# A change to a kernel

A Trainium2 kernel in Tile for eight cores. Each change is traced through the code before it is run; then its result is given, and at the end why.

## The inputs

From the reference program:

~~~python
D_MODEL = 2048
BATCH = 1
SEQ = 256
DEPTH = 1
HEAD_DIM = 128
ATTN_Q_HEADS = 16
ATTN_KV_HEADS = 4
ATTN_GROUP = ATTN_Q_HEADS // ATTN_KV_HEADS
IDX_HEADS = 16
IDX_DIM = 64
TOPK_MAX = 256
Q_BLOCK = 128
RET_HEADS = 8
RET_QK_DIM = 128
RET_V_DIM = 256
RET_CHUNK = 128
ROPE_BASE = 10000.0
D_FF = 4 * D_MODEL
EPS = 1e-6
ATTN_W = ATTN_Q_HEADS * HEAD_DIM
KV_W = ATTN_KV_HEADS * HEAD_DIM
IDX_Q_W = IDX_HEADS * IDX_DIM
RET_QK_W = RET_HEADS * RET_QK_DIM
RET_V_W = RET_HEADS * RET_V_DIM
IN_SPLITS = (ATTN_W, KV_W, KV_W, IDX_Q_W, IDX_DIM, IDX_HEADS,
             RET_QK_W, RET_QK_W, RET_V_W, RET_V_W, D_MODEL, D_MODEL)
D_IN = ATTN_W + 2 * KV_W + IDX_Q_W + IDX_DIM + IDX_HEADS + 2 * RET_QK_W + 2 * RET_V_W + 2 * D_MODEL
kernel_name = "hybrid_dsa_retention_gated_block"
_drawn_inputs = setup_float32
def setup_float32(seed: int = 0) -> dict:
    key = jax.random.key(0)
    ks = jax.random.split(key, 14)
    def w(k, shape, fan_in):
        return jax.random.normal(k, shape, jnp.float32) * fan_in ** -0.5
    def gain(k, shape):
        return 1.0 + 0.02 * jax.random.normal(k, shape, jnp.float32)
    return {
        "x": jax.random.normal(ks[0], (BATCH, SEQ, D_MODEL), jnp.float32),
        "ln1_g": gain(ks[1], (DEPTH, D_MODEL)),
        "w_in": w(ks[2], (DEPTH, D_MODEL, D_IN), D_MODEL),
        "q_norm_g": gain(ks[3], (DEPTH, HEAD_DIM)),
        "k_norm_g": gain(ks[4], (DEPTH, HEAD_DIM)),
        "ret_gn_g": gain(ks[5], (DEPTH, RET_V_W)),
        "ret_gn_b": 0.02 * jax.random.normal(ks[6], (DEPTH, RET_V_W), jnp.float32),
        "w_up_attn": w(ks[7], (DEPTH, ATTN_W, D_MODEL), ATTN_W),
        "w_up_ret": w(ks[8], (DEPTH, RET_V_W, D_MODEL), RET_V_W),
        "w_out": w(ks[9], (DEPTH, D_MODEL, D_MODEL), D_MODEL),
        "ln2_g": gain(ks[10], (DEPTH, D_MODEL)),
        "w_ff1": w(ks[11], (DEPTH, D_MODEL, D_FF), D_MODEL),
        "w_ff2": w(ks[12], (DEPTH, D_FF, D_MODEL), D_FF),
    }
def setup_float32(seed=0):
    import zlib
    import numpy as np
    out = dict(_drawn_inputs(seed))
    spreads = {}
    factors = {'ln1_g': 2.672,
     'q_norm_g': 8.0,
     'k_norm_g': 8.0,
     'ret_gn_g': 8.0,
     'ret_gn_b': 8.0,
     'ln2_g': 9.87}
    for name, (base, spread) in spreads.items():
        noise = np.random.default_rng([zlib.crc32(name.encode()), seed]).standard_normal(out[name].shape)
        drawn = base * np.exp(spread * noise) if base else spread * noise
        out[name] = __import__('jax').numpy.asarray(drawn.astype(out[name].dtype))
    for name, factor in factors.items():
        out[name] = (out[name] * factor).astype(out[name].dtype)
    return out
def setup_inputs():
    return {k: jnp.asarray(v).astype(jnp.bfloat16) for k, v in setup_float32(0).items()}
~~~

## The kernel

This version passes the check below.

~~~python
import numpy as np
from concourse import bass, mybir
from concourse.replica_groups import get_cc_xor_peer_info
BF = mybir.dt.bfloat16
F32 = mybir.dt.float32
ACTF = mybir.ActivationFunctionType
ALU = mybir.AluOpType
AX = mybir.AxisListType
G8 = [list(range(8))]
D = 2048
EPS = 1e-6
NEG = -1e30
O_AQ, O_AK, O_AV, O_IQ, O_IK, O_IW = 0, 2048, 2560, 3072, 4096, 4160
O_RQ, O_RK, O_RV, O_RG, O_GA, O_GB = 4176, 5200, 6224, 8272, 10320, 12368
SCALE = 128 ** -0.5
def input_shard_spec():
    return {}
def _tables():
    pos = np.arange(256, dtype=np.float64)
    inv = 10000.0 ** (-np.arange(0, 128, 2, dtype=np.float64) / 128)
    ang = pos[:, None] * inv[None]
    cs = np.stack([np.cos(ang), np.sin(ang)], 1)
    dec = np.zeros((8, 128, 2, 2), np.float32)
    for c in range(8):
        for j in range(2):
            lg = np.log(1.0 - 2.0 ** (-5.0 - (c // 2 * 2 + j)))
            d = np.exp(lg * pos) if c % 2 == 0 else np.exp(-lg * pos) * SCALE
            dec[c, :, :, j] = d.reshape(2, 128).T
    ca = np.zeros((8, 32, 256), np.float32)
    for c in range(8):
        for t in range(2):
            for i in range(16):
                ca[c, t * 16 + i] = np.where(np.arange(256) <= t * 128 + 16 * c + i, 0.0, NEG)
    return cs.astype(np.float32), dec, ca
def kernel(tc, ins, outs):
    nc = tc.nc
    V, S, P, T, Y = nc.vector, nc.scalar, nc.gpsimd, nc.tensor, nc.sync
    rot_np, dec_np, ca_np = _tables()
    rot_d = nc.inline_tensor(rot_np, name="rot_tab")
    dec_d = nc.inline_tensor(dec_np, name="dec_tab")
    ca_d = nc.inline_tensor(ca_np, name="ca_tab")
    pid = nc.partition_id()
    c256 = pid * 256
    c128 = pid * 128
    rqo = O_RQ + (pid % 2) * 1024 + (pid // 2) * 256
    kvo = O_AK + (pid % 2) * 512 + (pid // 2) * 128
    x_d = ins["x"][0]
    xv = x_d.rearrange("(t p) d -> p t d", p=128)
    w_in = ins["w_in"][0].rearrange("(k p) n -> p k n", p=128)
    w_ua = ins["w_up_attn"][0].rearrange("(k p) n -> p k n", p=128)
    w_ur = ins["w_up_ret"][0].rearrange("(k p) n -> p k n", p=128)
    w_o = ins["w_out"][0].rearrange("(k p) n -> p k n", p=128)
    w_1 = ins["w_ff1"][0].rearrange("(k p) n -> p k n", p=128)
    w_2 = ins["w_ff2"][0].rearrange("(k p) n -> p k n", p=128)
    out_d = outs[0][0]
    ds = bass.ds
    SYNC = mybir.DependencyInfo(mybir.DependencyClass.Sync, mybir.DependencyReason.DATA)
    hist = []
    def load(out, in_, slow=False, window=2.4, after=None):
        rows = 1
        for d in out.shape[:-1]:
            rows *= d
        run = out.shape[-1] * 2
        cost = rows * run / 333e3 * (2 if run < 512 else 1) + 0.02
        i = Y.dma_start(out, in_, allow_slow_non_contiguous=slow)
        if after is not None:
            tc.add_manual_dep(i.ins, after.ins.name, SYNC, reason="urgent exchange first")
        acc = 0.0
        for j in range(len(hist) - 1, -1, -1):
            if acc >= window:
                tc.add_manual_dep(i.ins, hist[j][0].ins.name, SYNC, reason="bounded loads in flight")
                break
            acc += hist[j][1]
        hist.append((i, cost))
    def ts(out, in0, s1, s2, op0, op1):
        return V.tensor_scalar(out, in0, s1, s2, op0, op1)
    def mul(out, in0, s1):
        return V.tensor_scalar(out, in0, s1, 0.0, ALU.mult, ALU.add)
    with (
        tc.sbuf_pool(name="cst", bufs=1) as cp,
        tc.sbuf_pool(name="agb", bufs=1) as ap,
        tc.sbuf_pool(name="wk", bufs=2) as wk,
        tc.sbuf_pool(name="wgt", bufs=1) as wp,
        tc.psum_pool(name="pm", bufs=4) as pm,
        tc.psum_pool(name="pt", bufs=2) as pt,
        tc.psum_pool(name="pa", bufs=2) as pa,
        tc.manual_schedule(engines={mybir.EngineType.PE, mybir.EngineType.SP, mybir.EngineType.Activation, mybir.EngineType.DVE, mybir.EngineType.Pool}),
    ):
        g1r = cp.tile([16, 128], BF, name="g1r")
        S.dma_start(g1r[:], ins["ln1_g"][0].rearrange("(k p) -> k p", p=128))
        e_b = ap.tile([128, 2, 256], BF, name="e_b")
        e_r = ap.tile([128, 8, 2, 256], BF, name="e_r", tag="e_ro")
        e_a = ap.tile([128, 8, 2, 256], BF, name="e_a")
        e_m = [ap.tile([128, 2, 8, 128], BF, name=f"e_m{h}") for h in range(2)]
        e_x = [ap.tile([128, 2, 8, 128], BF, name=f"e_x{h}") for h in range(2)]
        e_s = ap.tile([128, 8, 2], F32, name="e_s")
        e_ik = ap.tile([128, 8, 2, 32], BF, name="e_ik")
        rqk = ap.tile([128, 3, 2, 128], BF, name="rqk")
        kv = ap.tile([128, 2, 2, 128], BF, name="kv")
        e_iw = ap.tile([16, 8, 32], F32, name="e_iw")
        e_sc = ap.tile([128, 384], F32, name="e_sc", tag="e_sc")
        sc = ap.tile([128, 384], F32, name="sc")
        cc_cm = tc.collective(
            replica_groups=G8,
            shared_outs=[e_ik[:], e_iw[:], e_sc[:], e_b[:], kv[:], rqk[:]],
            sems=6)
        cc = cc_cm.__enter__()
        sem_i = [0]
        def send(dst, src, **kw):
            sm_ = cc.sems[sem_i[0]]
            sem_i[0] += 1
            n = cc.remote_dma_broadcast_einops(dst, src, remote_sem=sm_, **kw)
            cc.wait_inc(sm_, n, acquire=[dst])
        wz = wk.tile([128, 1024], BF, name="wz", tag="junk", bufs=1)
        V.memset(wz[:, 0:640], 0.0)
        pwz = pm.tile([128, 512], F32, name="pwz", tag="pm")
        for _ in range(5):
            T.matmul(pwz[:], wz[:, 0:128], wz[:, 128:640], start=True, stop=True)
        idb = cp.tile([128, 128], BF, name="idb")
        P.memset(idb[:], 0.0)
        P.affine_select(out=idb[:], in_=idb[:], compare_op=ALU.not_equal, fill=1.0, base=0, pattern=[[-1, 128]], channel_multiplier=1)
        ones = cp.tile([128, 128], F32, name="ones")
        V.memset(ones[:], 1.0)
        idf = cp.tile([128, 128], F32, name="idf")
        V.tensor_copy(idf[:], idb[:])
        m3 = cp.tile([128, 384], F32, name="m3")
        V.memset(m3[:], 1.0)
        for o in (0, 256):
            P.affine_select(out=m3[:, o:o + 128], in_=m3[:, o:o + 128], compare_op=ALU.is_ge, fill=0.0, base=0, pattern=[[1, 128]], channel_multiplier=-1)
        sel = cp.tile([128, 2, 32], F32, name="sel")
        V.memset(sel[:], 0.0)
        for t in range(2):
            V.reduce_sum(sel[:, t, t * 16:t * 16 + 16], idf[:].rearrange("p (r i) -> p i r", i=16), axis=AX.X)
        oner = cp.tile([1, 128], BF, name="oner")
        V.memset(oner[:], 1.0)
        onesb = cp.tile([128, 1], BF, name="onesb")
        V.memset(onesb[:], 1.0)
        mh6 = cp.tile([128, 2, 3], F32, name="mh6")
        V.memset(mh6[:], -0.5)
        mh = mh6[:, 0]
        par3 = cp.tile([128, 3], F32, name="par3")
        V.memset(par3[:], 1.0)
        V.memset(par3[:, 1:2], 0.0)
        par = cp.tile([128, 2], F32, name="par")
        warm = cp.tile([128, 1], F32, name="warm")
        S.activation(warm[:], mh6[:, 0, 0:1], ACTF.Tanh)
        xt = wp.tile([128, 2, D], BF, name="xt", tag="sE")
        for q in range(4):
            load(xt[:, :, q * 512:(q + 1) * 512], xv[:, :, q * 512:(q + 1) * 512])
        wi = wp.tile([128, 16, 128], BF, name="wi", tag="sW")
        wab_ = wp.tile([128, 7424], BF, name="wa", tag="sB")
        wa = wab_[:, 0:6144].rearrange("p (k n) -> p k n", k=16)
        wik = wab_[:, 6144:7424].rearrange("p (k n) -> p k n", k=16)
        for w, j in ((wi, 0), (wi, 1), (wik, 0), (wik, 1), (wi, 2), (wik, 2), (wi, 3), (wik, 3)):
            ks = slice(j * 4, j * 4 + 4)
            load(w[:, ks], w_in[:, ks, ds(O_IQ + c128, 128)] if w is wi else w_in[:, ks, O_IK:O_IK + 80])
        ca = cp.tile([32, 256], F32, name="ca")
        rows = cp.tile([1, 256], BF, name="rows")
        for j in range(2):
            P.dma_start(rows[:, j * 128:128 + j * 128], ins[("q_norm_g", "k_norm_g")[j]][0].unsqueeze(0))
        g2row = wk.tile([1, 256], BF, name="g2row", tag="f256", bufs=6)
        P.tensor_copy(par[:], par3[:, ds(pid % 2, 2)])
        P.dma_start(g2row[:], ins["ln2_g"][0][ds(c256, 256)].unsqueeze(0))
        gains = cp.tile([128, 768], BF, name="gains")
        gn = gains[:, 0:512].rearrange("p (a f) -> p a f", a=2)
        for j in range(4):
            ks = slice(j * 4, j * 4 + 4)
            load(wa[:, ks, 0:256], w_in[:, ks, ds(O_AQ + c256, 256)])
        for j in range(4):
            ks = slice(j * 4, j * 4 + 4)
            load(wa[:, ks, 256:384], w_in[:, ks, ds(kvo, 128)])
        load(ca[:], ca_d[ds(pid, 1)].rearrange("o p s -> (o p) s"))
        wr = wp.tile([128, 16, 512], BF, name="wr", tag="sA")
        rot = cp.tile([128, 2, 2, 64], F32, name="rot")
        def load_wr(j, after=None):
            ks = slice(j * 4, j * 4 + 4)
            load(wr[:, ks, 0:256], w_in[:, ks, ds(rqo, 256)], after=after)
            load(wr[:, ks, 256:512], w_in[:, ks, ds(O_RV + c256, 256)], after=after)
        load_wr(0)
        load_wr(1)
        dec = cp.tile([128, 2, 2], F32, name="dec")
        load(dec[:].rearrange("p a b -> p (a b)"), dec_d[ds(pid, 1)].rearrange("o p a b -> p (o a b)"))
        wab = wp.tile([128, 16, 2, 256], BF, name="wab", tag="sC")
        def load_wab(g, j, after=None):
            ks = slice(j * 8, j * 8 + 8)
            load(wab[:, ks, g], w_in[:, ks, ds((O_GA, O_GB)[g] + c256, 256)], after=after)
        g1f = cp.tile([128, 16], F32, name="g1f")
        hx = [wp.tile([128, 2, 256], BF, name=f"hx{k}") for k in range(16)]
        hh = [hx[k][:, 0] for k in range(16)]
        hl = [hx[k][:, 1] for k in range(16)]
        xo = cp.tile([128, 2, 256], BF, name="xo", tag="c1a")
        P.tensor_copy(xo[:], xt[:, :, ds(c256, 256)])
        for kk, pool, tag in [((0,), pt, "pt"), ((1,), pt, "pt"), ((2, 3), pa, "pa"), ((4, 5), pm, "pm"), ((6, 7), pm, "pm"), ((8, 9), pm, "pm"),
                              ((10, 11), pa, "pa"), ((12, 13), pm, "pm"), ((14, 15), pt, "pt")]:
            ptx = pool.tile([128, 2, 256], BF, name="ptx", tag=tag)
            for k in kk:
                for t in range(2):
                    T.transpose(ptx[:, k % 2, t * 128:(t + 1) * 128], xt[:, t, k * 128:(k + 1) * 128], idb[:])
            if kk == (0,):
                ptg = pa.tile([128, 16], BF, name="ptg", tag="pa")
                T.transpose(ptg[:], g1r[:], idb[0:16, 0:16])
                V.tensor_copy(g1f[:], ptg[:])
            for k in kk:
                if k in (5, 9, 13):
                    xg = wk.tile([128, 256], F32, name="xg", tag="f256", bufs=6)
                    S.activation(xg[:], ptx[:, k % 2], ACTF.Copy, scale=g1f[:, k:k + 1])
                    P.tensor_copy(hh[k], xg[:])
                    P.tensor_tensor(hl[k], xg[:], hh[k], ALU.subtract)
                else:
                    S.activation(hh[k], ptx[:, k % 2], ACTF.Copy, scale=g1f[:, k:k + 1])
            for k in kk:
                if k not in (5, 9, 13):
                    V.scalar_tensor_tensor(hl[k], ptx[:, k % 2], g1f[:, k:k + 1], hh[k], ALU.mult, ALU.subtract)
        class Proj:
            def __init__(self, w, n, lo=0, ps=None):
                self.ps = ps or [pm.tile([128, 512], F32, name="ps", tag="pm") for _ in range(2)]
                self.w, self.n, self.lo = w, n, lo
                self.todo = [(hh, k) for k in range(16)]
                self.i = 0
            def run(self, cnt):
                for _ in range(cnt):
                    src, k = self.todo[self.i]
                    for t in range(2):
                        T.matmul(self.ps[t][:, self.lo:self.lo + self.n], src[k][:, t * 128:(t + 1) * 128], self.w[:, k, self.lo:self.lo + self.n],
                                 start=(self.i == 0), stop=(self.i == len(self.todo) - 1))
                    self.i += 1
        ms = cp.tile([128, 2, 2], F32, name="ms")
        bst = cp.tile([128, 2, 6], F32, name="bst")
        def square(t, j):
            junk = wk.tile([128, 1024], BF, name="junk", tag="junk", bufs=1)
            S.activation(junk[:], xt[:, t, j * 1024:(j + 1) * 1024], ACTF.Square, scale=float(D) ** -0.5, accum_out=ms[:, t, j:j + 1])
        square(0, 0)
        square(0, 1)
        pi = pt.tile([128, 256], F32, name="pi", tag="pt")
        pik = pa.tile([80, 2, 32], F32, name="pik", tag="pa")
        def g1(src, j):
            for k in range(j * 4, j * 4 + 4):
                T.matmul(pi[:], wi[:, k], src[k], start=(src is hh and k == 0), stop=(src is hl and k == 15))
        def pik_run(j):
            for k in range(j * 4, j * 4 + 4):
                T.matmul(pik[:], wik[:, k], hx[k][:, :, ds(pid * 32, 32)], start=(k == 0), stop=(k == 15))
        g1(hh, 0)
        g1(hl, 0)
        g1(hh, 1)
        pik_run(0)
        g1(hl, 1)
        pik_run(1)
        ptx2 = pm.tile([128, 2, 256], BF, name="ptx2", tag="pm")
        for f in range(2):
            for t in range(2):
                T.transpose(ptx2[:, f, t * 128:(t + 1) * 128], xo[:, t, f * 128:(f + 1) * 128], idb[:])
        g1(hh, 2)
        g1(hl, 2)
        pik_run(2)
        g1(hh, 3)
        pqk = pm.tile([128, 258], F32, name="pqk", tag="pm")
        T.matmul(pqk[:, 0:256], oner[:], rows[:, 0:256], start=True, stop=True)
        for j in range(2):
            T.matmul(pqk[:, 256 + j:257 + j], g2row[:, j * 128:(j + 1) * 128], oner[:, 0:1], start=True, stop=True)
        pik_run(3)
        ikf = cp.tile([128, 32], F32, name="ikf")
        ikm = cp.tile([128, 2, 32], BF, name="ikm")
        iwm = cp.tile([16, 32], F32, name="iwm")
        V.bn_stats(bst[:, 0], xt[:, 1, 1024:1536])
        V.reduce_sum(iwm[:], pik[64:80].rearrange("p s t -> p t s"), axis=AX.X)
        send(e_iw[:], iwm[:], repeat="R p t -> S p R t")
        for o in (0, 64):
            V.reduce_sum(ikf[o:o + 64], pik[0:64].rearrange("p s t -> p t s"), axis=AX.X)
        V.tensor_copy(ikm[:, 0], ikf[:])
        V.tensor_tensor(ikm[:, 1], ikf[:], ikm[:, 0], ALU.subtract)
        send(e_ik[:], ikm[:], repeat="R p s t -> S p R s t")
        g1(hl, 3)
        iqs = [cp.tile([128, 256], BF, name="iq0", tag="c1b"), wk.tile([128, 256], BF, name="iq1", tag="f256", bufs=6)]
        hp = [slice(0, 64), slice(64, 128)]
        for h in range(2):
            S.activation(iqs[h][hp[h]], pi[hp[h]], ACTF.Copy)
        xoT = cp.tile([128, 2, 256], F32, name="xoT")
        S.activation(xoT[:], ptx2[:], ACTF.Copy)
        S.activation(gains[:, 512:768], pqk[:, 0:256], ACTF.Copy)
        g2f = cp.tile([128, 2], F32, name="g2f")
        S.activation(g2f[:], pqk[:, 256:258], ACTF.Copy)
        square(1, 0)
        for h in range(2):
            V.tensor_tensor(iqs[h][hp[1 - h]], pi[hp[h]], iqs[h][hp[h]], ALU.subtract)
        V.bn_stats(bst[:, 1], xt[:, 1, 1536:2048])
        g4 = Proj(wa, 256)
        g4.run(6)
        iwt = cp.tile([128, 2, 2], F32, name="iwt")
        piw = pt.tile([128, 32], F32, name="piw", tag="pt")
        for t in range(2):
            T.transpose(piw[:, t * 16:(t + 1) * 16], e_iw[:, t * 4:(t + 1) * 4].rearrange("p r t -> p (r t)"), idf[0:16, 0:16])
        for t in range(2):
            S.activation(iwt[:, t], piw[:, ds(pid * 2 + t * 16, 2)], ACTF.Copy)
        bag = cp.tile([128, 2], F32, name="bag")
        V.bn_aggr(bag[:], bst[:])
        V.scalar_tensor_tensor(bag[:, 1:2], bag[:, 0:1], bag[:, 0:1], bag[:, 1:2], ALU.mult, ALU.add)
        mul(ms[:, 1, 1:2], bag[:, 1:2], 0.5)
        mse = cp.tile([128, 2], F32, name="mse")
        V.scalar_tensor_tensor(mse[:], ms[:, :, 0], EPS, ms[:, :, 1], ALU.add, ALU.add)
        r = cp.tile([128, 2], F32, name="r")
        P.tensor_tensor(r[:], mse[:], mh[:, 0:2], ALU.pow)
        kgs = cp.tile([128, 128], F32, name="kgs")
        g4.run(3)
        for t in range(2):
            n = 128 * (t + 1)
            sct = sc[:, t * 128:t * 128 + n]
            if t == 1:
                g4.run(3)
                rh = cp.tile([128, 2], F32, name="rh")
                mul(rh[:], r[:], 0.5)
                rhb = cp.tile([128, 2, 2], BF, name="rhb")
                V.tensor_copy(rhb[:, 0], rh[:])
                V.tensor_tensor(rhb[:, 1], rh[:], rhb[:, 0], ALU.subtract)
            for h in range(2):
                pl = pa.tile([128, 512], F32, name="pl", tag="pa")
                qs = iqs[h][:, t * 128:(t + 1) * 128]
                for b in range(2):
                    T.matmul(pl[:, 0:n], qs, e_ik[:, 0:t * 4 + 4, b], start=(b == 0), stop=(b == 1))
                if h == 0:
                    ts(sct, pl[:, 0:n], 0.0, iwt[:, t, 0:1], ALU.max, ALU.mult)
                else:
                    tmp = wk.tile([128, 256], F32, name="stmp", tag="f256", bufs=6)
                    ts(tmp[:, 0:n], pl[:, 0:n], 0.0, iwt[:, t, 1:2], ALU.max, ALU.mult)
                    hold_s = V.tensor_tensor(sct, sct, tmp[:, 0:n], ALU.add)
        send(e_sc[:], sc[:], rearrange="R (S i) f -> S (R i) f")
        load_wr(2, hold_s)
        load_wr(3, hold_s)
        load(rot[:], rot_d.rearrange("(t p) a d -> p t a d", p=128))
        wg = wp.tile([128, 16, 256], BF, name="wg", tag="sD")
        for j in range(2):
            load(wg[:, j * 8:(j + 1) * 8], w_in[:, j * 8:(j + 1) * 8, ds(O_RG + c256, 256)])
        g4.run(4)
        rnp = cp.tile([128, 2], F32, name="rnp")
        rbc = cp.tile([128, 256], F32, name="rbc", tag="c1b")
        prb = pa.tile([128, 512], F32, name="prb", tag="pa")
        for t in range(2):
            for i in range(2):
                T.matmul(prb[:, t * 128:(t + 1) * 128], rhb[:, i, t:t + 1].to_broadcast([128, 128]), idb[:], start=(i == 0), stop=(i == 1))
        V.tensor_copy(rbc[:], prb[:, 0:256])
        V.tensor_tensor(kgs[:], gains[:, 512:640], gains[:, 640:768], ALU.mult)
        ts(kgs[:], kgs[:], par[:, 0:1], par[:, 1:2], ALU.mult, ALU.add)
        epr = cp.tile([128, 2, 3], F32, name="epr")
        for t in range(2):
            mul(epr[:, t], mse[:, t:t + 1].to_broadcast([128, 3]), EPS)
        mul(rnp[:], r[:], par[:, 1:2])
        gk = Proj(wa, 128, 256, g4.ps)
        gk.run(16)
        psa = g4.ps
        aqk = cp.tile([128, 2, 2, 128], BF, name="aqk")
        s3 = cp.tile([128, 2, 3], F32, name="s3")
        rn = cp.tile([128, 2, 3], F32, name="rn")
        for t in range(2):
            sq = wk.tile([128, 3, 128], BF, name="sq", tag="sq", bufs=1)
            for h in (0, 1, 2):
                S.activation(sq[:, h], psa[t][:, h * 128:(h + 1) * 128], ACTF.Square, scale=128 ** -0.5, accum_out=s3[:, t, h:h + 1])
        g2 = Proj(wr, 512)
        g2.run(2)
        psw = pa.tile([32, 256], F32, name="psw", tag="pa")
        T.matmul(psw[:], sel[:, 1], e_sc[:, 128:384], start=True, stop=False)
        T.matmul(psw[:, 0:128], sel[:, 0], e_sc[:, 0:128], start=False, stop=True)
        work = cp.tile([32, 256], F32, name="work", tag="c1c")
        bsel = cp.tile([32, 256], BF, name="bsel")
        V.tensor_tensor(work[:], psw[:], rbc[0:32, :], ALU.mult)
        V.tensor_tensor(work[:], work[:], ca[:], ALU.add)
        m8 = cp.tile([32, 8], F32, name="m8")
        def topk(n):
            for _ in range(n):
                V.max(m8[:], work[:])
                V.match_replace(work[:], m8[:], work[:], -3e38)
        topk(2)
        V.tensor_tensor(rn[:], s3[:], epr[:], ALU.add)
        P.tensor_tensor(rn[:], rn[:], mh6[:], ALU.pow)
        topk(2)
        V.scalar_tensor_tensor(rn[:, :, 2], rn[:, :, 2], par[:, 0:1], rnp[:], ALU.mult, ALU.add)
        for t in range(2):
            hold_k = V.scalar_tensor_tensor(kv[:, ds(pid % 2, 1), t].rearrange("p o d -> p (o d)"), psa[t][:, 256:384], rn[:, t, 2:3], kgs[:], ALU.mult, ALU.mult)
            for h in range(2):
                S.activation(aqk[:, t, h], psa[t][:, h * 128:(h + 1) * 128], ACTF.Copy, scale=rn[:, t, h:h + 1])
        sm_ = cc.sems[sem_i[0]]
        sem_i[0] += 1
        for arm in tc.SwitchCoreId([mybir.EngineType.Pool]):
            peer = get_cc_xor_peer_info(arm.logical, 1, node_id_4=arm.node_id_4)
            half = kv[:, arm.logical % 2]
            cc.remote_dma(half, half, remote_sem=sm_, pid=peer.peer_pid, routing_id=peer.peer_routing_id, dma_engine_mask=peer.peer_dma_mask)
        cc.wait_inc(sm_, 16, acquire=[kv[:]])
        topk(4)
        bt = wk.tile([32, 256], F32, name="bt", tag="f256", bufs=6)
        hold_c = ts(bt[:], work[:], -2e38, NEG, ALU.is_gt, ALU.mult)
        hold_b = V.tensor_tensor(bsel[:], bt[:], ca[:], ALU.add)
        send(e_b[:], bsel[:], repeat="R (t i) f -> S (R i) t f", sizes={"t": 2})
        def load_k(w, d, c0, after, *parts):
            for a, b in parts:
                load(w[:, a:b], d[:, a:b, ds(c0, 256)], after=after)
        for j in range(2):
            load(gains[:, j * 256:(j + 1) * 256], ins[("ret_gn_g", "ret_gn_b")[j]][0][ds(c256, 256)].unsqueeze(0).to_broadcast([128, 256]))
        load_k(wab[:, :, 0], w_in, O_GA + c256, None, (0, 4), (4, 8))
        load_k(wab[:, :, 0], w_in, O_GA + c256, hold_k, (8, 12), (12, 16))
        load_k(wab[:, :, 1], w_in, O_GB + c256, hold_k, (0, 4), (4, 8), (8, 10))
        load_k(wab[:, :, 1], w_in, O_GB + c256, hold_b, (10, 16))
        wur = wp.tile([128, 16, 256], BF, name="wur", tag="sU")
        wua = wp.tile([128, 16, 256], BF, name="wua", tag="sV")
        wo = wp.tile([128, 16, 256], BF, name="wo")
        load_k(wua, w_ua, c256, hold_b, (0, 3))
        g2.run(12)
        aT = cp.tile([128, 3, 256], BF, name="aT")
        pta = pt.tile([128, 4, 128], BF, name="pta", tag="pt")
        for h in range(2):
            for t in range(2):
                T.transpose(pta[:, h * 2 + t], aqk[:, t, h], idb[:])
        S.activation(aT[:, 0:2], pta[:].rearrange("p (h t) d -> p h (t d)", h=2), ACTF.Copy)
        pr = cp.tile([128, 2, 2, 256], BF, name="pr", tag="c2b")
        pe = wk.tile([128, 2, 2, 256], BF, name="pe", tag="junk", bufs=1)
        def score(t):
            n = 128 * (t + 1)
            pss = pa.tile([128, 2, 256], F32, name="pss", tag="pa")
            for h in range(2):
                T.matmul(pss[:, h, 0:n], aT[:, h, t * 128:(t + 1) * 128], aT[:, 2, 0:n], start=True, stop=False)
                T.matmul(pss[:, h, 0:n], idb[:], e_b[:, t, 0:n], start=False, stop=True)
            mx = wk.tile([128, 2], F32, name="mx", tag="mx")
            V.reduce_max(mx[:], pss[:, :, 0:n], axis=AX.X)
            nm = wk.tile([128, 2], F32, name="nm", tag="nm")
            mul(nm[:], mx[:], -SCALE)
            ls = wk.tile([128, 2], F32, name="ls", tag="ls")
            for h in range(2):
                S.activation(pe[:, t, h, 0:n], pss[:, h, 0:n], ACTF.Exp, bias=nm[:, h:h + 1], scale=SCALE, accum_out=ls[:, h:h + 1])
            return ls
        def normal(t, ls):
            n = 128 * (t + 1)
            rl = wk.tile([128, 2], F32, name="rl", tag="rl")
            V.reciprocal(rl[:], ls[:])
            for h in range(2):
                mul(pr[:, h, t, 0:n], pe[:, t, h, 0:n], rl[:, h:h + 1])
        g2.run(2)
        psr = g2.ps
        rv = cp.tile([128, 2, 256], BF, name="rv")
        def rotary(t):
            t1 = wk.tile([128, 2, 2, 64], F32, name="rt1", tag="f256", bufs=6)
            t2 = wk.tile([128, 2, 2, 64], F32, name="rt2", tag="f256", bufs=6)
            rs = wk.tile([128, 2], F32, name="rs", tag="rs")
            mul(rs[:], dec[:, t], r[:, t:t + 1])
            if t == 0:
                xin = psr[t][:, 0:256].rearrange("p (q h d) -> p q h d", q=2, h=2)
                for q in range(2):
                    for i, o in ((0, t1), (1, t2)):
                        V.scalar_tensor_tensor(o[:, q], xin[:, q], rs[:, q:q + 1], rot[:, t, i].unsqueeze(1).to_broadcast([128, 2, 64]), ALU.mult, ALU.mult)
            else:
                xs = wk.tile([128, 2, 2, 64], F32, name="xs", tag="f256", bufs=6)
                for q in range(2):
                    S.activation(xs[:, q].rearrange("p h d -> p (h d)"), psr[t][:, q * 128:(q + 1) * 128], ACTF.Copy, scale=rs[:, q:q + 1])
                tabs = [rot[:, t, i].unsqueeze(1).unsqueeze(1).to_broadcast([128, 2, 2, 64]) for i in range(2)]
                P.tensor_tensor(t1[:], xs[:], tabs[0], ALU.mult)
                P.tensor_tensor(t2[:], xs[:], tabs[1], ALU.mult)
            return t1, t2
        def combine(t, t1, t2):
            V.tensor_tensor(rqk[:, 0:3:2, t, 0:64], t1[:, :, 0], t2[:, :, 1], ALU.subtract)
            return V.tensor_tensor(rqk[:, 0:3:2, t, 64:128], t1[:, :, 1], t2[:, :, 0], ALU.add)
        r1 = rotary(1)
        combine(0, *rotary(0))
        hold_z = combine(1, *r1)
        sm2 = cc.sems[sem_i[0]]
        sem_i[0] += 1
        for arm in tc.SwitchCoreId([mybir.EngineType.Pool]):
            peer = get_cc_xor_peer_info(arm.logical, 1, node_id_4=arm.node_id_4)
            cc.remote_dma(rqk[:, 1], rqk[:, 2 - arm.logical % 2 * 2], remote_sem=sm2, pid=peer.peer_pid, routing_id=peer.peer_routing_id, dma_engine_mask=peer.peer_dma_mask)
        cc.wait_inc(sm2, 16, acquire=[rqk[:]])
        load_k(wua, w_ua, c256, hold_z, (3, 7), (7, 11), (11, 16))
        load_k(wur, w_ur, c256, hold_z, (0, 7), (7, 13))
        e_f = wp.tile([128, 3, 8, 128], BF, name="e_f", tag="sW")
        e_f3 = ap.tile([128, 8, 128], BF, name="e_f3", tag="e_sc")
        e_f3f = e_f3[:].rearrange("p r f -> p (r f)")
        e_fs = [e_f[:, 0], e_f[:, 1], e_f[:, 2]] + [e_f3f[:, a:b].rearrange("p (r f) -> p r f", r=8) for a, b in ((0, 704), (704, 1024))]
        cc_cm.__exit__(None, None, None)
        cc2_cm = tc.collective(replica_groups=G8, shared_outs=[e_r[:], e_a[:], e_m[0][:], e_m[1][:], e_x[0][:], e_x[1][:], e_s[:], e_f[:], e_f3[:]], sems=21)
        cc = cc2_cm.__enter__()
        sem_i[0] = 0
        av = kv[:, 1]
        g3 = Proj(wg, 256)
        ug = cp.tile([128, 2, 2, 256], F32, name="ug")
        class Gate:
            def __init__(self, g, ct):
                self.g, self.ct, self.k = g, ct, 0
            def run(self, cnt):
                g, ct = self.g, self.ct
                if self.k == 0:
                    self.pg = pm.tile([128, 256], F32, name="pg", tag="pm")
                for _ in range(cnt):
                    k = self.k
                    T.matmul(self.pg[:], wab[:, k, g, ct * 128:(ct + 1) * 128], hh[k], start=(k == 0), stop=(k == 15))
                    self.k += 1
            def done(self):
                self.run(16 - self.k)
                tg = wk.tile([128, 256], F32, name="tg", tag="f256", bufs=6)
                V.tensor_tensor(tg[:], self.pg[:], rbc[:], ALU.mult)
                S.activation(ug[:, self.g, self.ct], tg[:], ACTF.Tanh)
        ga0, ga1, gb0, gb1 = [Gate(g, ct) for g in range(2) for ct in range(2)]
        g3.run(10)
        ptk = pt.tile([128, 256], BF, name="ptk", tag="pt")
        for t in range(2):
            T.transpose(ptk[:, t * 128:(t + 1) * 128], kv[:, 0, t], idb[:])
        S.activation(aT[:, 2], ptk[:], ACTF.Copy)
        g3.run(6)
        for t in range(2):
            S.activation(rv[:, t], psr[t][:, 256:512], ACTF.Copy, scale=r[:, t:t + 1])
        ga0.run(3)
        ls0 = score(0)
        ls1 = score(1)
        normal(0, ls0)
        normal(1, ls1)
        w1 = [wp.tile([128, 2, 16, 256], BF, name=f"w1_{j}", tag="s" + "BA"[j]) for j in range(2)]
        def load_w1(c, after=None, qs=(0, 1, 2, 3)):
            for q in qs:
                ks = slice(q * 4, q * 4 + 4)
                load(w1[c // 2][:, c % 2, ks], w_1[:, ks, ds(pid * 1024 + c * 256, 256)], after=after)
        def load_w1s(src, a, b, after):
            w1v = w_1.rearrange("p (r s) n -> p s r n", s=2)
            load(w1[0][:, 0, src * 8 + a:src * 8 + b], w1v[:, src, a:b, ds(pid * 1024, 256)], after=after)
        w2 = [None] * 4
        def load_w2(j, after):
            w2[j] = wp.tile([128, 2, 2048], BF, name=f"w2_{j}", tag="s" + "DEUV"[j])
            for q in range(2):
                load(w2[j][:, q], w_2[:, ds(pid * 8 + j * 2 + q, 1)].rearrange("p o n -> p (o n)"), after=after)
        pTt = cp.tile([128, 2, 3, 128], BF, name="pTt")
        oaT = cp.tile([128, 2, 256], BF, name="oaT")
        us = [wk.tile([128, 256], F32, name=f"u{t}", tag="f256", bufs=6) for t in range(2)]
        sgg = cp.tile([128, 2, 256], F32, name="sgg", tag="c2a")
        sgb = cp.tile([128, 2, 256], F32, name="sgb", tag="c2d")
        def silu_b(t):
            P.tensor_tensor(sgb[:, t], us[t][:], gn[:, 1], ALU.mult)
        def silu_a(t):
            S.activation(us[t][:], g3.ps[t][:, 0:256], ACTF.Tanh, scale=rh[:, t:t + 1])
        def silu_v(t):
            ts(us[t][:], us[t][:], 1.0, rh[:, t:t + 1], ALU.add, ALU.mult)
            V.tensor_tensor(us[t][:], us[t][:], g3.ps[t][:, 0:256], ALU.mult)
            P.tensor_tensor(sgg[:, t], us[t][:], gn[:, 0], ALU.mult)
        ga0.run(8)
        ptr = pt.tile([128, 2, 2, 128], BF, name="ptr", tag="pt")
        for q in range(2):
            for t in range(2):
                T.transpose(ptr[:, q, t], rqk[:, ds(pid % 2 + q, 1), t].rearrange("p o d -> p (o d)"), idb[:])
        rT = cp.tile([128, 2, 256], BF, name="rT")
        S.activation(rT[:], ptr[:].rearrange("p q t d -> p q (t d)"), ACTF.Copy)
        silu_a(0)
        ga0.run(5)
        ga1.run(5)
        pin = pa.tile([128, 512], F32, name="pin", tag="pa")
        T.matmul(pin[:, 0:256], rT[:, 1, 0:128], rT[:, 0, 0:256], start=True, stop=True)
        T.matmul(pin[:, 256:384], rT[:, 1, 128:256], rT[:, 0, 128:256], start=True, stop=True)
        inn = cp.tile([128, 384], BF, name="inn")
        V.tensor_tensor(inn[:], pin[:, 0:384], m3[:], ALU.mult)
        for h in range(2):
            ptp = pt.tile([128, 3, 128], BF, name="ptp", tag="pt")
            T.transpose(ptp[:, 0], pr[:, h, 0, 0:128], idb[:])
            T.transpose(ptp[:, 1], pr[:, h, 1, 0:128], idb[:])
            T.transpose(ptp[:, 2], pr[:, h, 1, 128:256], idb[:])
            S.activation(pTt[:, h], ptp[:], ACTF.Copy)
        silu_a(1)
        silu_v(0)
        silu_b(0)
        ga1.run(3)
        py = pa.tile([128, 2, 256], F32, name="py", tag="pa")
        T.matmul(py[:, 0], inn[:, 0:128], rv[:, 0], start=True, stop=True)
        T.matmul(py[:, 1], inn[:, 128:256], rv[:, 0], start=True, stop=False)
        T.matmul(py[:, 1], inn[:, 256:384], rv[:, 1], start=False, stop=True)
        ga1.run(1)
        po = pa.tile([128, 2, 256], F32, name="po", tag="pa")
        for h in range(2):
            T.matmul(po[:, h, 0:128], av[:, 0], pTt[:, h, 0], start=True, stop=True)
            T.matmul(po[:, h, 128:256], av[:, 0], pTt[:, h, 1], start=True, stop=False)
            T.matmul(po[:, h, 128:256], av[:, 1], pTt[:, h, 2], start=False, stop=True)
        hold_a = S.activation(oaT[:], po[:], ACTF.Copy)
        silu_v(1)
        send(e_a[:], oaT[:], repeat="R p f t -> S p R f t")
        silu_b(1)
        load_k(wur, w_ur, c256, hold_a, (13, 16))
        load_k(wo, w_o, c256, hold_a, (0, 3))
        orb = cp.tile([128, 2, 256], BF, name="orb")
        mv = cp.tile([128, 2, 2], F32, name="mv")
        rsd = cp.tile([128, 2], F32, name="rsd")
        for t in range(2):
            st = wk.tile([128, 6], F32, name="st", tag="st")
            V.bn_stats(st[:], py[:, t])
            V.bn_aggr(mv[:, t], st[:])
        ts(rsd[:], mv[:, :, 1], EPS, 0.0, ALU.add, ALU.add)
        P.tensor_tensor(rsd[:], rsd[:], mh[:, 0:2], ALU.pow)
        yns = []
        for t in range(2):
            yn = wk.tile([128, 256], F32, name="yn", tag="f256", bufs=6)
            V.scalar_tensor_tensor(yn[:], py[:, t], mv[:, t, 0:1], sgg[:, t], ALU.subtract, ALU.mult)
            yns.append(yn)
        for t in range(2):
            V.scalar_tensor_tensor(orb[:, t], yns[t][:], rsd[:, t:t + 1], sgb[:, t], ALU.mult, ALU.add)
        ga0.done()
        ga1.done()
        gb0.run(16)
        gb1.run(8)
        pto = pt.tile([128, 2, 256], BF, name="pto", tag="pt")
        for f in range(2):
            for t in range(2):
                T.transpose(pto[:, f, t * 128:(t + 1) * 128], orb[:, t, f * 128:(f + 1) * 128], idb[:])
        orT = cp.tile([128, 2, 256], BF, name="orT")
        hold_r = V.tensor_copy(orT[:], pto[:])
        send(e_r[:], orT[:], repeat="R p f t -> S p R f t")
        gb0.done()
        gb1.done()
        load_k(wo, w_o, c256, hold_r, (3, 10), (10, 16))
        g2h = cp.tile([128, 2], F32, name="g2h")
        mul(g2h[:], g2f[:], 0.5)
        xgT = cp.tile([128, 2, 256], F32, name="xgT")
        for ct in range(2):
            mul(xgT[:, ct], xoT[:, ct], g2f[:, ct:ct + 1])
        mT = [cp.tile([128, 2, 128], BF, name=f"mT{h}") for h in range(2)]
        hs = [slice(0, 128), slice(128, 256)]
        pus = [pm.tile([128, 2, 128], F32, name="pu", tag="pm") for _ in range(2)]
        m1s = [wk.tile([128, 2, 128], F32, name="m1", tag="m1") for _ in range(2)]
        def up(s, out, h, ct):
            w, e = ((wur, e_r), (wua, e_a))[s]
            for k in range(16):
                T.matmul(out, w[:, k, ct * 128:(ct + 1) * 128], e[:, k // 2, k % 2, hs[h]], start=(k == 0), stop=(k == 15))
        for h in range(2):
            for ct in range(2):
                up(1, pus[h][:, ct], h, ct)
            V.scalar_tensor_tensor(m1s[h][:], ug[:, 0, :, hs[h]], 1.0, pus[h][:], ALU.add, ALU.mult)
        hold_m, hold_x = {}, {}
        for h in range(2):
            for ct in range(2):
                pu = pa.tile([128, 128], F32, name="pur", tag="pa")
                up(0, pu[:], h, ct)
                m2 = wk.tile([128, 128], F32, name="m2", tag="f256", bufs=6)
                V.scalar_tensor_tensor(m2[:], ug[:, 1, ct, hs[h]], 1.0, pu[:], ALU.add, ALU.mult)
                hold_m[h, ct] = V.tensor_tensor(mT[h][:, ct], m1s[h][:, ct], m2[:], ALU.add)
                send(e_m[h][:, ct], mT[h][:, ct], repeat="R p t -> S p R t")
        load_w1s(0, 0, 4, hold_r)
        load_w1s(0, 4, 8, hold_r)
        load_w1s(1, 0, 2, hold_m[0, 0])
        load_w1s(1, 2, 4, hold_m[0, 1])
        load_w1s(1, 4, 8, hold_m[1, 1])
        x2T = cp.tile([128, 2, 256], BF, name="x2T", tag="c2a")
        x2g = [cp.tile([128, 2, 128], BF, name=f"x2g{h}") for h in range(2)]
        for h in range(2):
            pxs = [pm.tile([128, 128], F32, name="px", tag="pm") for _ in range(2)]
            for src in range(2):
                for ct in range(2):
                    px = pxs[ct]
                    for r_ in range(8):
                        T.matmul(px[:], wo[:, r_ * 2 + src, ct * 128:(ct + 1) * 128], e_m[h][:, src, r_], start=(src == 0 and r_ == 0), stop=(src == 1 and r_ == 7))
            for ct in range(2):
                hold_x[h, ct] = V.scalar_tensor_tensor(x2g[h][:, ct], pxs[ct][:], g2h[:, ct:ct + 1], xgT[:, ct, hs[h]], ALU.mult, ALU.add)
                send(e_x[h][:, ct], x2g[h][:, ct], repeat="R p t -> S p R t")
            for ct in range(2):
                V.scalar_tensor_tensor(x2T[:, ct, hs[h]], pxs[ct][:], 0.5, xoT[:, ct, hs[h]], ALU.mult, ALU.add)
        load_w1(1, hold_x[0, 1], (0,))
        load_w1(1, hold_x[1, 1], (1, 2, 3))
        for a, b in ((0, 2), (2, 4)):
            load(w1[1][:, 0, a:b], w_1[:, a:b, ds(pid * 1024 + 512, 256)], after=hold_x[1, 1])
        load_w1(2, hold_x[1, 1], (1, 2, 3))
        load_w1(3)
        for j in range(4):
            load_w2(j, None)
        x2q = cp.tile([128, 2, 256], BF, name="x2q", tag="c1a")
        S.activation(x2q[:], x2T[:], ACTF.Square, scale=float(D) ** -0.5)
        hT = [cp.tile([128, 8, 128], BF, name=f"hT{h}", tag="c2" + "ed"[h]) for h in range(2)]
        def ff1(h, c, between=None):
            early = c == 0 or (c == 1 and h == 0)
            if early:
                pfs = [pm.tile([128, 128], F32, name="pf", tag="pm") for _ in range(2)]
                pfs = [p_[:] for p_ in pfs]
            else:
                pf = pm.tile([128, 2, 128], F32, name="pf", tag="pm")
                pfs = [pf[:, ct] for ct in range(2)]
            if c == 0:
                order = [(ct, src, r_) for src in range(2) for g in range(2) for ct in range(2) for r_ in range(g * 4, g * 4 + 4)]
            elif early:
                order = [(ct, src, r_) for g in range(4) for ct in range(2) for r_ in range(g * 2, g * 2 + 2) for src in range(2)]
            else:
                order = [(ct, src, r_) for ct in range(2) for r_ in range(8) for src in range(2)]
            for i, (ct, src, r_) in enumerate(order):
                if i == 16 and between is not None:
                    between()
                T.matmul(pfs[ct], w1[c // 2][:, c % 2, src * 8 + r_ if c == 0 else r_ * 2 + src, ct * 128:(ct + 1) * 128], e_x[h][:, src, r_],
                         start=(src == 0 and r_ == 0), stop=(src == 1 and r_ == 7))
            rl_ = wk.tile([128, 2, 128], F32, name="rl_", tag="rl_")
            if early:
                for ct in range(2):
                    S.activation(rl_[:, ct], pfs[ct], ACTF.Relu)
            else:
                S.activation(rl_[:], pf[:], ACTF.Relu)
            V.tensor_tensor(hT[h][:, c * 2:(c + 1) * 2], rl_[:], rl_[:], ALU.mult)
        def ff1_both(c):
            pfs = {(h, ct): (pm, pa)[h].tile([128, 128], F32, name="pf", tag=("pm", "pa")[h]) for h in range(2) for ct in range(2)}
            for r_ in range(8):
                for h in range(2):
                    for ct in range(2):
                        for src in range(2):
                            T.matmul(pfs[h, ct][:], w1[c // 2][:, c % 2, r_ * 2 + src, ct * 128:(ct + 1) * 128], e_x[h][:, src, r_],
                                     start=(src == 0 and r_ == 0), stop=(src == 1 and r_ == 7))
            for h in range(2):
                rl_ = wk.tile([128, 2, 128], F32, name="rl_", tag="rl_")
                for ct in range(2):
                    S.activation(rl_[:, ct], pfs[h, ct][:], ACTF.Relu)
                V.tensor_tensor(hT[h][:, c * 2:(c + 1) * 2], rl_[:], rl_[:], ALU.mult)
        x2k = cp.tile([128, 2, 256], F32, name="x2k", tag="c2b")
        def token_major():
            pxk = pt.tile([128, 2, 256], BF, name="pxk", tag="pt")
            for t in range(2):
                for ct in range(2):
                    T.transpose(pxk[:, t, ct * 128:(ct + 1) * 128], x2T[:, ct, hs[t]], idb[:])
            V.tensor_copy(x2k[:], pxk[:])
        ff1(0, 0, token_major)
        pss2 = pa.tile([128, 512], F32, name="pss2", tag="pa")
        for t in range(2):
            for ct in range(2):
                T.matmul(pss2[:, t:t + 1], x2q[:, ct, hs[t]], onesb[:], start=(ct == 0), stop=(ct == 1))
        ssb = cp.tile([128, 2], F32, name="ssb")
        V.tensor_copy(ssb[:], pss2[:, 0:2])
        send(e_s[:], ssb[:], repeat="R p t -> S p R t")
        ff1(1, 0)
        ff1(0, 1)
        s2 = cp.tile([128, 2], F32, name="s2")
        V.reduce_sum(s2[:], e_s[:].rearrange("p r t -> p t r"), axis=AX.X)
        r2 = cp.tile([128, 2], F32, name="r2")
        ts(s2[:], s2[:], EPS, 0.0, ALU.add, ALU.add)
        V.reciprocal(r2[:], s2[:])
        ff1(1, 1)
        ff1_both(2)
        ff1(0, 3)
        ff1(1, 3)
        fT = wp.tile([128, 4, 1024], BF, name="fT", tag="sC")
        obs = [cp.tile([128, 256], BF, name=f"ob{t}") for t in range(2)]
        eos = [e_m[t][:].rearrange("p a b c -> p (a b c)").rearrange("p (r f) -> p r f", r=8) for t in range(2)]
        chunks = [(0, 0, 128), (0, 128, 128), (1, 0, 128), (1, 128, 88), (1, 216, 40)]
        fTs = [fT[:, c].rearrange("p (s f) -> p s f", s=8) for c in range(3)] + [fT[:, 3, a:b].rearrange("p (s f) -> p s f", s=8) for a, b in ((0, 704), (704, 1024))]
        class Part:
            def __init__(self, group, pool=None):
                c, g0, gn_ = self.group = group
                self.k = 0
                if pool is None:
                    self.pz = pm.tile([128, gn_, chunks[c][2]], F32, name="pz", tag="pm")
                else:
                    self.pz = pool.tile([128, gn_, chunks[c][2]], F32, name="pz", tag="pa")
            def run(self, cnt):
                c, g0, gn_ = self.group
                t, lo, n = chunks[c]
                for _ in range(cnt):
                    k = self.k
                    w = w2[k // 2][:, k % 2].rearrange("p (s f) -> p s f", s=8)
                    T.matmul(self.pz[:], hT[t][:, k], w[:, g0:g0 + gn_, lo:lo + n], start=(k == 0), stop=(k == 7))
                    self.k += 1
            def evac(self, e="a"):
                c, g0, gn_ = self.group
                if e == "a":
                    return S.activation(fTs[c][:, g0:g0 + gn_], self.pz[:], ACTF.Copy)
                return V.tensor_copy(fTs[c][:, g0:g0 + gn_], self.pz[:])
        def swap(c):
            send(e_fs[c], fTs[c], rearrange="R p s f -> s p R f")
        last_mm = [None]
        def total(c):
            t, lo, n = chunks[c]
            if c < 3:
                pq = wk.tile([128, 128], F32, name="pq", tag="dg")
                V.reduce_sum(pq[:, 0:n], e_fs[c].rearrange("p r f -> p f r"), axis=AX.X)
            else:
                pq = pa.tile([128, 128], F32, name="pq", tag="pa")
                for k in range(8):
                    last_mm[0] = T.matmul(pq[:, 0:n], idb[:], e_fs[c][:, k], start=(k == 0), stop=(k == 7))
            V.scalar_tensor_tensor(obs[t][:, lo:lo + n], pq[:, 0:n], r2[:, t:t + 1], x2k[:, t, lo:lo + n], ALU.mult, ALU.add)
        def store(t, lo, n):
            send(eos[t][:, :, lo:lo + n], obs[t][:, lo:lo + n], repeat="R p f -> S p R f")
        def final(t, a, b, after=None):
            i = Y.dma_start(out_d[t * 128 + a:t * 128 + b, :], eos[t][a:b].rearrange("p r f -> p (r f)"))
            if after is not None:
                tc.add_manual_dep(i.ins, after.ins.name, SYNC, reason="exchanges first")
        firsts = [Part(g) for g in [(0, 0, 4), (0, 4, 4), (1, 0, 4), (1, 4, 4)]]
        for _ in range(7):
            for p_ in firsts:
                p_.run(1)
        nxt = Part((2, 0, 4), pa)
        nxt.run(2)
        for p_, e in zip(firsts, "avav"):
            p_.run(1)
            p_.evac(e)
        swap(0)
        swap(1)
        nxt.run(6)
        nxt.evac()
        p_ = Part((2, 4, 4))
        p_.run(8)
        p_.evac()
        total(0)
        store(0, 0, 128)
        swap(2)
        total(1)
        store(0, 128, 128)
        final(0, 0, 32)
        for g in [(3, 0, 4), (3, 4, 4)]:
            p_ = Part(g)
            p_.run(8)
            p_.evac()
        swap(3)
        total(2)
        for g in [(4, 0, 4), (4, 4, 4)]:
            p_ = Part(g)
            p_.run(8)
            p_.evac()
        swap(4)
        store(1, 0, 128)
        total(3)
        store(1, 128, 88)
        total(4)
        store(1, 216, 40)
        final(0, 32, 128, last_mm[0])
        final(1, 0, 128)
        cc2_cm.__exit__(None, None, None)
~~~

## The check

Each version is built for the chip and then run in the instruction-level simulator with its race detector on. The run must end, and the outputs must be finite and agree with the reference within bounds. A version can fail by a data race, a semaphore race, a deadlock, NaN or inf, wrong values, a read of memory that it has not written, or a refusal by the build. The simulator fills memory that was never written with NaN and refuses most reads of bytes that still belong to an earlier tile. Tile gives a tile its slot at its first write; tiles of one tag take their slots in the order in which the code first writes them, while other ready work may be reordered; a deadlock over slots is found when the kernel is built.

## Change 1, to the kernel above

~~~diff
--- before.py
+++ after.py
@@ -698,14 +698,13 @@
                 for ct in range(2):
                     S.activation(rl_[:, ct], pfs[h, ct][:], ACTF.Relu)
                 V.tensor_tensor(hT[h][:, c * 2:(c + 1) * 2], rl_[:], rl_[:], ALU.mult)
-        x2k = cp.tile([128, 2, 256], F32, name="x2k", tag="c2b")
-        def token_major():
-            pxk = pt.tile([128, 2, 256], BF, name="pxk", tag="pt")
-            for t in range(2):
-                for ct in range(2):
-                    T.transpose(pxk[:, t, ct * 128:(ct + 1) * 128], x2T[:, ct, hs[t]], idb[:])
-            V.tensor_copy(x2k[:], pxk[:])
-        ff1(0, 0, token_major)
+        x2ks = [None, None]
+        def token_major(t):
+            pxk = pt.tile([128, 256], BF, name="pxk", tag="pt")
+            for ct in range(2):
+                T.transpose(pxk[:, ct * 128:(ct + 1) * 128], x2T[:, ct, hs[t]], idb[:])
+            x2ks[t] = pxk
+        ff1(0, 0, lambda: token_major(0))
         pss2 = pa.tile([128, 512], F32, name="pss2", tag="pa")
         for t in range(2):
             for ct in range(2):
@@ -762,7 +761,7 @@
                 pq = pa.tile([128, 128], F32, name="pq", tag="pa")
                 for k in range(8):
                     last_mm[0] = T.matmul(pq[:, 0:n], idb[:], e_fs[c][:, k], start=(k == 0), stop=(k == 7))
-            V.scalar_tensor_tensor(obs[t][:, lo:lo + n], pq[:, 0:n], r2[:, t:t + 1], x2k[:, t, lo:lo + n], ALU.mult, ALU.add)
+            V.scalar_tensor_tensor(obs[t][:, lo:lo + n], pq[:, 0:n], r2[:, t:t + 1], x2ks[t][:, lo:lo + n], ALU.mult, ALU.add)
         def store(t, lo, n):
             send(eos[t][:, :, lo:lo + n], obs[t][:, lo:lo + n], repeat="R p f -> S p R f")
         def final(t, a, b, after=None):
@@ -796,11 +795,12 @@
             p_.run(8)
             p_.evac()
         swap(3)
-        total(2)
         for g in [(4, 0, 4), (4, 4, 4)]:
             p_ = Part(g)
             p_.run(8)
             p_.evac()
+        token_major(1)
+        total(2)
         swap(4)
         store(1, 0, 128)
         total(3)
~~~

### Trace

1. The diff, hunk by hunk.
 - Hunk 1 drops the SBUF tile `x2k` (F32 `[128, 2, 256]`, tag "c2b") and the copy `V.tensor_copy(x2k[:], pxk[:])`. `token_major(t)` now makes one PSUM tile per `t`, BF `[128, 256]`, pool `pt`, tag "pt", and keeps it in `x2ks[t]`. Only `token_major(0)` runs inside `ff1(0, 0, ...)`.
 - Hunk 2: in `total`, the in1 operand `x2k[:, t, lo:lo + n]` becomes `x2ks[t][:, lo:lo + n]`.
 - Hunk 3: `total(2)` moves below the group-4 parts, after a new `token_major(1)` and before `swap(4)`.

2. Is each `x2ks[t]` set before it is read? `chunks = [(0, 0, 128), (0, 128, 128), (1, 0, 128), (1, 128, 88), (1, 216, 40)]`. `total(0)` and `total(1)` use t=0, set inside `ff1(0, 0)`: with c=0 the order list has 2*2*2*4 = 32 entries, so `i == 16` is reached and `between()` runs. `total(2)`, `total(3)` and `total(4)` use t=1, and `token_major(1)` stands just above `total(2)`. Python never indexes None. The column ranges are 0:128, 128:256 for t=0 and 0:128, 128:216, 216:256 for t=1, all inside 256. Both halves of each tile are written by the two transposes (`ct` 0 and 1), so every byte read has a writer.

3. Is the transpose source still alive for the late call? `x2T` has tag "c2a", shared with `sgg`; `sgg` comes first, and no tile after `x2T` uses "c2a". Its four pieces are written by the `V.scalar_tensor_tensor(x2T[:, ct, hs[h]], ...)` lines in the `x2g` loop, before `ff1`. `x2q` is a separate tile. `idb` has its own slot. The late transpose reads valid data.

4. Do the "pt" slots allow two tiles held for long? The pool has `bufs=2`. The last users in code order are `ptp` (h=0), `ptp` (h=1), `pto`, then the two `pxk`. The first `pxk` needs the slot of `ptp` h=1, released after `S.activation(pTt[:, h], ptp[:], ...)`. The second needs the slot of `pto`, released after `hold_r = V.tensor_copy(orT[:], pto[:])`. Neither release waits on a later instruction. After `token_major(0)` nothing but `token_major(1)` asks for "pt": `pss2`, `pz` and `pq` use `pa` or `pm`. So holding `x2ks[0]` through `total(1)` and `x2ks[1]` through `total(4)` starves nobody. No slot deadlock.

5. Banks: `pm` 4 + `pt` 2 + `pa` 2 = 8, all of PSUM. The new tile is 256 * 2 = 512 bytes per partition and still takes one bank. `x2ks[0]` and `x2ks[1]` lie in different banks, so the PE transposes of t=1 do not share a bank with the Vector reads of t=0; Vector reads of `x2ks[1]` wait for its transposes through Tile's tracking. A transpose of 2-byte elements needs unit step and even, 4-byte-aligned runs; these runs are 128 elements starting at bytes 0 and 256. Clean.

6. Dtype and values. The old copy turned BF PSUM to F32 SBUF, which is exact. A direct Vector read of BF from PSUM is allowed at element-aligned addresses; starts 0, 128 and 216 elements are bytes 0, 256 and 432. The numbers entering the add are the same.

7. Order of the exchanges after the move. Before: `swap(3)`, `total(2)`, group-4 parts, `swap(4)`, `store(1, 0, 128)`. Now: `swap(3)`, parts, `token_major(1)`, `total(2)`, `swap(4)`, `store(1, 0, 128)`. `total` contains no `send`, so the numbering of `cc.sems` is unchanged. The sends of the second collective are `e_a` 1, `e_r` 1, `e_m` 4, `e_x` 4, `e_s` 1, swaps 5, stores 5 = 21, equal to `sems=21`. `store(1, 0, 128)` still follows the write of `obs[1][:, 0:128]`.

8. Can the moved `total(2)` make a cycle across cores? It needs `e_fs[2]`, filled by `swap(2)`, which each core issues before its group-3 parts. The parts of group 4 evacuate with `S.activation` (default "a"), not on Vector, so `total(2)` holds up no evacuation. The new transposes on PE need only `x2T`, `idb` and a free "pt" slot. `swap(4)` needs only `fTs[4]`. No cycle.

9. Operand legality of `total` per chunk. The instruction is `V.scalar_tensor_tensor(obs[t]..., pq[:, 0:n], r2[:, t:t + 1], x2ks[t][:, lo:lo + n], ALU.mult, ALU.add)`.
 - c = 0, 1, 2: `pq = wk.tile(...)`, tag "dg", is SBUF. Tensor inputs are one SBUF and one PSUM; `r2` is a `[P, 1]` scalar. Legal.
 - c = 3, 4: `pq = pa.tile([128, 128], F32, name="pq", tag="pa")` is PSUM, filled by eight matmuls against `idb`. In1 is `x2ks[1]`, also PSUM. Both tensor inputs are now in PSUM.

10. Is the double PSUM input in step 9 harmless? The Trainium skill's PSUM page states that a VectorE instruction may take at most one tensor input from PSUM, and that with two the chip reads the second as zeros and raises no error. Pointer scalars are not counted, but `x2ks[1]` is a full tensor operand of 88 and then 40 columns, so the exemption does not cover it. With the old line in1 was `x2k`, SBUF, so the rule was kept; the change breaks it at `total(3)` and `total(4)`.

11. What would follow if the instruction were let through as the chip takes it? For tokens 128 to 255, columns 128 to 255 of every core's 256-column share, the residual term would be zero. `obs[1]` would hold only the scaled feed-forward sum. That is finite but wrong: the residual carries `x`, of unit spread, plus the block's first half. Nothing later restores it, since `store(1, 128, 88)` and `store(1, 216, 40)` ship these bytes directly.

12. Is any other operand of the kernel affected? The other readers of the removed tile are none: `x2k` appeared only in `token_major` and `total`. Tag "c2b" now has just `pr`, which frees space. `V.bn_stats`, the `V.tensor_tensor` evacuations and the rotary reads are untouched and each takes one PSUM tensor at most.

13. Weighing. Names, slots, banks, semaphore counts and order all close. The one fault is certain on every schedule: `total(3)` and `total(4)` give the Vector engine two PSUM tensors. It is visible from the operands' memory spaces alone when the instruction is created, so a check on operands meets it first, as a refusal by the build. The printed lines do not show that check; without it the effect is the missing residual of step 11, and a simulator that ignored the rule would let the version through. The forecast is a build refusal, with wrong values as the next possibility.

Verdict before the run: the build refuses it (chance of passing: 14 in 100).

### Result

The version was refused by the build.

~~~text
AssertionError: scalar_tensor_tensor: in0 and in1 cannot both be in PSUM; an instruction reads at most one non-scalar input from PSUM (copy one to SBUF first)
~~~

## Trying a fix

Steps 9 and 10 found it: at `total(3)` and `total(4)`, in0 `pq` from `pa` and in1 `x2ks[1]` from `pt` are the two PSUM inputs refused. One needs an SBUF copy; copying `pq` keeps the residual in PSUM as the change intended.

~~~diff
--- before.py
+++ after.py
@@ -759,7 +759,9 @@
                 V.reduce_sum(pq[:, 0:n], e_fs[c].rearrange("p r f -> p f r"), axis=AX.X)
             else:
-                pq = pa.tile([128, 128], F32, name="pq", tag="pa")
+                pqp = pa.tile([128, 128], F32, name="pqp", tag="pa")
                 for k in range(8):
-                    last_mm[0] = T.matmul(pq[:, 0:n], idb[:], e_fs[c][:, k], start=(k == 0), stop=(k == 7))
+                    last_mm[0] = T.matmul(pqp[:, 0:n], idb[:], e_fs[c][:, k], start=(k == 0), stop=(k == 7))
+                pq = wk.tile([128, 128], F32, name="pq", tag="dg")
+                V.tensor_copy(pq[:, 0:n], pqp[:, 0:n])
             V.scalar_tensor_tensor(obs[t][:, lo:lo + n], pq[:, 0:n], r2[:, t:t + 1], x2ks[t][:, lo:lo + n], ALU.mult, ALU.add)
         def store(t, lo, n):
~~~

Every `total` now reads `pq` from SBUF and only `x2ks[t]` from PSUM. The F32 copy changes no value and covers exactly the columns read. Tag "dg" keeps its size and two slots; each new `pq` needs only the slot of a `total` already issued. The semaphore count stays at 21. What remains is a fault in the long-held `pt` tiles that the refusal hid, which steps 4 and 5 make unlikely. Chance of passing: 90 in 100.

The patched version passed the check.

The run confirms that the build accepts the pair once `pq` is in SBUF, and that the long-held `pt` tiles pass the check; the patched version was not run on a chip. The patch cures the fault. It gives up none of the late transposes or the PSUM residual, but adds a Vector copy to `total(3)` and `total(4)`. `S.activation` with `ACTF.Copy` in that branch could do the copy as well.

## Why change 1 failed

The rule that decides the case is the Trainium skill's: a VectorE instruction may take at most one tensor input from PSUM, pointer scalars not counted. Before the change, `V.tensor_copy(x2k[:], pxk[:])` put the residual in SBUF, so `total` stayed within that limit on both branches, wherever its in0 lay.

On a chip. The build refuses this version, so no program exists and nothing reaches a chip.

The trace in hindsight. Steps 9 and 10 decided it: for c = 3, 4 "In1 is `x2ks[1]`, also PSUM", against the one-tensor rule.

Step 12 is false in "which frees space". `pr` is 2 * 2 * 256 * 2 = 2048 bytes per partition and the removed `x2k` was 2 * 256 * 4 = 2048; a slot is sized to its largest tile, so "c2b" stays at 2048 bytes. The verdict did not rest on it. Step 4's "`pss2`, `pz` and `pq` use `pa` or `pm`" holds for `pq` only at c = 3, 4; for c = 0, 1, 2 `pq` is a `wk` tile in SBUF, as step 9 says. Its slot finding stands, since none of these tiles uses "pt".

The counts in steps 2, 5 and 7 hold: 32 order entries, 8 banks, 21 sends.

The result settles step 13's doubt: the build does check the memory of both inputs. That part was a guess, as the printed lines show no such check. Step 11's missing residual was not run. The patched version's pass bears out the slot and order findings of steps 4, 7 and 8.

To carry over. When a copy from PSUM to SBUF is removed and its readers take the PSUM tile directly, check every VectorE reader, branch by branch, for a second non-scalar input that is also in PSUM.
